# A change to a kernel

A Trainium2 kernel in Tile. Each change is traced through the code before it is run; then its result is given, and at the end why.

## The reference

~~~python
import numpy as np
def setup_inputs():
    batch, seq_len, d_model = (16, 2048, 256)
    return {'w': np.random.randn(d_model).astype(np.float32) * 0.1, 'u': np.random.randn(d_model).astype(np.float32), 'k': np.random.randn(batch, seq_len, d_model).astype(np.float32), 'v': np.random.randn(batch, seq_len, d_model).astype(np.float32)}
def reference(w: np.ndarray, u: np.ndarray, k: np.ndarray, v: np.ndarray) -> np.ndarray:
    batch, seq_len, d_model = k.shape
    output = np.zeros_like(v)
    for b in range(batch):
        aa = np.zeros(d_model, dtype=np.float32)
        bb = np.zeros(d_model, dtype=np.float32)
        pp = np.full(d_model, -1e+38, dtype=np.float32)
        for t in range(seq_len):
            kk = k[b, t, :].copy()
            vv = v[b, t, :].copy()
            ww = u + kk
            qq = np.maximum(pp, ww)
            e1 = np.exp(pp - qq)
            e2 = np.exp(ww - qq)
            output[b, t, :] = (e1 * aa + e2 * vv) / (e1 * bb + e2 + 1e-08)
            ww = pp - w + kk
            qq = np.maximum(ww, kk)
            e1 = np.exp(ww - qq)
            e2 = np.exp(kk - qq)
            aa = e1 * aa + e2 * vv
            bb = e1 * bb + e2
            pp = qq
    return output.astype(np.float32)
import numpy as _np_drawn
_drawn = setup_inputs
def setup_inputs():
    _np_drawn.random.seed(64133007)
    return _drawn()
~~~

## The kernel

This version passes the check below.

~~~python
from contextlib import ExitStack
import concourse.bass as bass
import concourse.tile as tile
from concourse import bass_utils, mybir
from concourse._compat import with_exitstack
F32 = mybir.dt.float32
F32R = mybir.dt.float32r
BF16 = mybir.dt.bfloat16
ALU = mybir.AluOpType
ACT = mybir.ActivationFunctionType
@with_exitstack
def kernel_body(
    ctx: ExitStack,
    tc: tile.TileContext,
    w: bass.AP,
    u: bass.AP,
    k: bass.AP,
    v: bass.AP,
    out: bass.AP,
):
    nc = tc.nc
    K = tc.keep_in_program_order
    PE, DVE, SC, POOL, SP = nc.tensor, nc.vector, nc.scalar, nc.gpsimd, nc.sync
    B, T, Dm = k.shape
    HS = 63
    TC = 2 * HS
    T0 = T % TC
    NST = T // TC
    D = 2 * Dm
    GB = T0
    NG = 3
    NK = 6
    AHEAD = 4
    LAG = 9
    RS = 2.0 ** -43
    LNRS = 43 * 0.6931471805599453
    CAP = 68.0
    consts = ctx.enter_context(tc.tile_pool(name="consts", bufs=1))
    kpool = ctx.enter_context(tc.tile_pool(name="kpool", bufs=1))
    vpool = ctx.enter_context(tc.tile_pool(name="vpool", bufs=NK))
    ezpool = ctx.enter_context(tc.tile_pool(name="ezpool", bufs=LAG + 2))
    opool = ctx.enter_context(tc.tile_pool(name="opool", bufs=3))
    small = ctx.enter_context(tc.tile_pool(name="small", bufs=2))
    psx = ctx.enter_context(tc.tile_pool(name="psx", bufs=1, space=bass.MemoryType.PSUM))
    psd = ctx.enter_context(tc.tile_pool(name="psd", bufs=1, space=bass.MemoryType.PSUM))
    psn = ctx.enter_context(tc.tile_pool(name="psn", bufs=1, space=bass.MemoryType.PSUM))
    pst = ctx.enter_context(tc.tile_pool(name="pst", bufs=1, space=bass.MemoryType.PSUM))
    w_row = w.unsqueeze(0)
    u_row = u.unsqueeze(0)
    K(SC.preload_act_table_set("natural_log_exp_and_others"))
    kts = [kpool.tile([128, 4, Dm], F32R, tag=f"kt{j}", name=f"kt{j}") for j in range(NK)]
    kth = [kpool.tile([128, 4, Dm], F32R, tag=f"kth{j}", name=f"kth{j}") for j in range(2)]
    vth = [kpool.tile([128, 4, Dm], BF16, tag=f"vth{j}", name=f"vth{j}") for j in range(2)]
    pairs = [("head", 0), ("head", 1)]
    for c in range(NST):
        for p in range(4):
            pairs.append((c, p))
    NP = len(pairs)
    kt_of, vt_of = {}, {}
    def const_rows(kt, r):
        for row, src in ((r, w_row), (r + 1, u_row)):
            K(POOL.dma_start(out=kt[row:row + 1, :, :],
                             in_=src.unsqueeze(1).broadcast_to([1, 4, Dm])))
    def load(n):
        c, p = pairs[n]
        if c == "head":
            kt, vt = kth[p], vth[p]
            if p == 1:
                K(DVE.memset(kt.bitcast(F32), 0.0))
                K(DVE.memset(vt, 0.0))
            for i in range(2 if p == 0 else 1):
                for g in range(NG):
                    b = 6 * (2 * p + i) + 2 * g
                    if b >= B:
                        continue
                    ks = k[b:b + 2, 0:T0, :].rearrange("n t d -> t n d")
                    vs = v[b:b + 2, 0:T0, :].rearrange("n t d -> t n d")
                    K(POOL.dma_start(out=kt[g * GB:(g + 1) * GB, 2 * i:2 * i + 2, :], in_=ks))
                    K(POOL.dma_start(out=vt[g * GB:(g + 1) * GB, 2 * i:2 * i + 2, :], in_=vs))
            const_rows(kt, NG * GB)
        else:
            t0 = T0 + c * TC
            m = n - 2
            kt = kts[m % NK]
            if m < NK:
                const_rows(kt, 0)
            vt = vpool.tile([128, 4, Dm], BF16, tag="vt", name="vt")
            ks = k[4 * p:4 * p + 4, t0:t0 + TC, :].rearrange("n t d -> t n d")
            vs = v[4 * p:4 * p + 4, t0:t0 + TC, :].rearrange("n t d -> t n d")
            K(POOL.dma_start(out=kt[2:2 + TC, :, :], in_=ks))
            K(POOL.dma_start(out=vt[0:TC, :, :], in_=vs))
        kt_of[n], vt_of[n] = kt, vt
    load(0)
    load(1)
    def build(name, fill, steps, dtypes):
        f = consts.tile([128, 128], F32, tag=f"{name}_f", name=f"{name}_f")
        K(POOL.memset(f, fill))
        steps(f)
        made = []
        for j, (dt, rows, scale) in enumerate(dtypes):
            t = consts.tile([128, 128], dt, tag=f"{name}_{j}", name=f"{name}_{j}")
            if scale == 1.0:
                K(DVE.tensor_copy(t, f))
            else:
                K(DVE.tensor_single_scalar(t, f, scale, op=ALU.mult))
            made.append(t)
        return made
    def select(ap, cmp, fill, base, cm, n, step):
        K(POOL.affine_select(out=ap, in_=ap, pattern=[[step, n]], compare_op=cmp,
                             fill=fill, base=base, channel_multiplier=cm))
    GE, NE = ALU.is_ge, ALU.not_equal
    NH = NG * GB
    def head_blocks(f):
        K(POOL.memset(f[0:GB, GB:128], 0.0))
        K(POOL.memset(f[GB:2 * GB, 2 * GB:128], 0.0))
    def nleh(f):
        select(f, GE, 0.0, -1, -1, 128, 1)
        head_blocks(f)
        K(POOL.memset(f[:, NH:128], 0.0))
        for g in range(NG):
            K(POOL.memset(f[g * GB:(g + 1) * GB, NH + g:NH + g + 1], 0.5))
        K(POOL.memset(f[NH:128, :], 0.0))
        K(POOL.iota(f[NH:NH + 1, 0:NH], pattern=[[0, NG], [1, GB]], base=1,
                    channel_multiplier=0, allow_small_or_imprecise_dtypes=True))
        K(POOL.memset(f[NH:NH + 1, NH:NH + NG], -0.5 * GB))
    def nlzh(f):
        select(f, GE, 0.0, -1, -1, 128, 1)
        select(f, NE, 1.0, 0, -1, 128, 1)
        head_blocks(f)
        K(POOL.memset(f[NH:128, :], 0.0))
        K(POOL.memset(f[NH:NH + 2, :], 1.0))
        K(POOL.iota(f[NH:NH + 1, 0:NH], pattern=[[0, NG], [1, GB]], base=0,
                    channel_multiplier=0, allow_small_or_imprecise_dtypes=True))
        K(POOL.memset(f[:, NH:128], 0.0))
    def lh(f):
        select(f, GE, 0.0, -1, -1, 128, 1)
        head_blocks(f)
        K(POOL.memset(f[:, NH:128], 0.0))
    def ident(f):
        select(f, NE, 1.0, 0, -1, 128, 1)
    def nle(f):
        select(f, GE, 0.0, 1, -1, 128, 1)
        K(POOL.memset(f[0:HS + 2, HS:TC], 0.0))
        K(POOL.memset(f[:, TC:128], 0.0))
        K(POOL.memset(f[:, TC + 1:128], 0.5))
        K(POOL.memset(f[0:HS + 2, TC:TC + 1], 0.5))
        K(POOL.memset(f[0:HS + 2, TC + 1:128], 0.0))
        K(POOL.memset(f[0:2, :], 0.0))
        K(POOL.iota(f[0:1, 0:TC], pattern=[[0, 2], [1, HS]], base=1,
                    channel_multiplier=0, allow_small_or_imprecise_dtypes=True))
        K(POOL.memset(f[0:1, TC:128], -0.5 * HS))
    def nlz(f):
        select(f, GE, 0.0, 1, -1, 128, 1)
        select(f, NE, 1.0, 2, -1, 128, 1)
        K(POOL.memset(f[0:HS + 2, HS:TC], 0.0))
        K(POOL.memset(f[0:2, :], 1.0))
        K(POOL.iota(f[0:1, 0:TC], pattern=[[0, 2], [1, HS]], base=0,
                    channel_multiplier=0, allow_small_or_imprecise_dtypes=True))
        K(POOL.memset(f[:, TC:128], 0.0))
    def lfull(f):
        select(f, GE, 0.0, -1, -1, 128, 1)
        K(POOL.memset(f[0:HS, HS:TC], 0.0))
        select(f[:, 0:HS], GE, 1.0, 125, -1, HS, 0)
        select(f[:, 0:HS], GE, 0.0, 126, -1, HS, 0)
        select(f[:, HS:TC], GE, 1.0, 126, -1, HS, 0)
        K(POOL.memset(f[:, TC:128], 0.0))
    ONE = (BF16, 128, 1.0)
    SCL = (BF16, 128, RS)
    (NLEh,) = build("nleh", -1.0, nleh, [(F32R, 128, 1.0)])
    (NLZh,) = build("nlzh", -1.0, nlzh, [(F32R, 128, 1.0)])
    (NLE,) = build("nle", -1.0, nle, [(F32R, 128, 1.0)])
    (NLZ,) = build("nlz", -1.0, nlz, [(F32R, 128, 1.0)])
    for n in range(2, 2 + AHEAD - 2):
        load(n)
    Id, IdN = build("ident", 0.0, ident, [ONE, SCL])
    Lh, LhN = build("lh", 1.0, lh, [ONE, SCL])
    Lf, LfN = build("lfull", 1.0, lfull, [ONE, SCL])
    OH = consts.tile([128, 256], BF16, tag="OH", name="OH")
    K(POOL.memset(OH, 0.0))
    K(POOL.memset(OH[:, 128 + 8:128 + 9], 1.0))
    K(POOL.memset(OH[0:64, 128:129], 1.0))
    K(POOL.affine_select(out=OH[:, 128:129], in_=OH[:, 128:129], pattern=[[0, 1]], compare_op=GE,
                         fill=0.0, base=HS - 1, channel_multiplier=-1))
    K(POOL.affine_select(out=OH[:, 136:137], in_=OH[:, 136:137], pattern=[[0, 1]], compare_op=GE,
                         fill=0.0, base=-HS, channel_multiplier=1))
    OHh = consts.tile([128, 256], BF16, tag="OHh", name="OHh")
    K(POOL.memset(OHh, 0.0))
    for g in range(NG):
        K(POOL.memset(OHh[g * GB:(g + 1) * GB, 128 + g:129 + g], 1.0))
    EZ, X_of = {}, {}
    def tiles_of(n):
        return 1 if pairs[n] == ("head", 1) else 2
    def logs(n):
        head = pairs[n][0] == "head"
        kr = NH + 2 if head else 128
        X = psx.tile([128, 2, 2, D], F32, tag="X", name="X")
        kt = kt_of[n].rearrange("p (i n) d -> p i (n d)", i=2)
        for q, m in enumerate((NLEh, NLZh) if head else (NLE, NLZ)):
            for i in range(tiles_of(n)):
                K(PE.matmul(X[:, q, i, :], m[0:kr, :], kt[0:kr, i, :], start=True, stop=True))
        X_of[n] = X
    def exps(n):
        ez = ezpool.tile([128, 4, 2, D], BF16, tag="ez", name="ez")
        EZ[n] = ez
        i = tiles_of(n)
        K(SC.activation(ez[:, 0:2, 0:i, :], X_of.pop(n)[:, :, 0:i, :], ACT.Exp))
    def times_v(n):
        ez = EZ[n]
        i = tiles_of(n)
        r = NH if pairs[n][0] == "head" else TC
        vt = vt_of[n].rearrange("p (i n) d -> p i (n d)", i=2)
        K(DVE.tensor_mul(ez[0:r, 2:4, 0:i, :], ez[0:r, 0:2, 0:i, :],
                         vt[0:r, 0:i, :].unsqueeze(1).broadcast_to([r, 2, i, D])))
    TOT, SUMS, FAC = {}, {}, {}
    def step_of(n):
        return -1 if n < 2 else (n - 2) // 4
    def last_of(c):
        return 1 if c < 0 else 4 * c + 5
    def sums(n):
        c = step_of(n)
        head = c < 0
        if n in (0,) or (not head and (n - 2) % 4 == 0):
            TOT[c] = pst.tile([128, D], F32, tag="tot", name="tot")
        tot = TOT[c]
        r = NH if head else TC
        first = n == 0 or (not head and (n - 2) % 4 == 0)
        for i in range(tiles_of(n)):
            for q in range(2):
                row = 16 * q + (3 * (2 * n + i) if head else 2 * ((n - 2) % 4) + i)
                oh = OHh if head else OH
                K(PE.matmul(tot, oh[0:r, 128 - row:256 - row], EZ[n][0:r, 2 * q, i, :],
                            start=first and i == 0 and q == 0,
                            stop=n == last_of(c) and i == tiles_of(n) - 1 and q == 1,
                            skip_group_check=True))
    def gather_factor(n):
        c = step_of(n)
        head = c < 0
        if n == 0 or (not head and (n - 2) % 4 == 0):
            FAC[c] = small.tile([64, 2, 64], BF16, tag="fac", name="fac")
        f = FAC[c]
        if head:
            for i in range(tiles_of(n)):
                g = 3 * (2 * n + i)
                e = min(g + 3, 8)
                for j in range(g, e):
                    K(SP.dma_start(out=f[8 * j:8 * j + 8, 0, :],
                                   in_=EZ[n][NH + j - g:NH + j - g + 1, 0, i, :].rearrange("o (x c) -> o x c", c=64)))
        else:
            p = (n - 2) % 4
            for h in range(2):
                K(SP.dma_start(out=f[16 * p:16 * p + 16, h, :],
                               in_=EZ[n][TC + h:TC + h + 1, 0, :, :].rearrange("o i (x c) -> o (i x) c", c=64)))
    def copy_sums(c):
        ts = small.tile([32, D], F32, tag="ts", name="ts")
        K(DVE.tensor_copy(ts, TOT.pop(c)[0:32, :]))
        t = small.tile([64, 2, 2, 64], F32, tag="tsum", name="tsum")
        for h in range(1 if c < 0 else 2):
            for q in range(2):
                r = 16 * q + 8 * h
                K(SP.dma_start(out=t[:, h, q, :], in_=ts[r:r + 8, :].rearrange("r (x c) -> r x c", c=64)))
        SUMS[c] = t
    st = {}
    def state_logs(c):
        lf = small.tile([64, 2, 64], F32, tag="lf", name="lf")
        H = 1 if c < 0 else 2
        K(SC.activation(lf[:, 0:H, :], FAC.pop(c)[:, 0:H, :], ACT.Ln))
        st[c, "lf"] = lf
    def state_offsets(c):
        lf = st.pop((c, "lf"))
        S = small.tile([64, 3, 64], F32, tag="S", name="S")
        ex = small.tile([64, 4, 64], F32, tag="ex", name="ex")
        if c < 0:
            K(DVE.tensor_copy(S[:, 2, :], lf[:, 0, :]))
            K(DVE.scalar_tensor_tensor(ex[:, 2, :], S[:, 2, :], 0.0, lf[:, 0, :], ALU.max, ALU.subtract))
        else:
            K(DVE.tensor_copy(S[:, 0, :], st.pop((c - 1, "S"))[:, 2, :]))
            for h in range(2):
                K(DVE.scalar_tensor_tensor(S[:, h + 1, :], S[:, h, :], 0.0, lf[:, h, :], ALU.max, ALU.add))
            K(DVE.tensor_scalar(ex[:, 0:2, :], S[:, 1:3, :], -1.0, 0.0, ALU.mult, ALU.max))
            K(DVE.scalar_tensor_tensor(ex[:, 2:4, :], S[:, 1:3, :], 0.0, lf, ALU.max, ALU.subtract))
        st[c, "S"] = S
        st[c, "ex"] = ex
    def state_weights(c):
        g = small.tile([64, 4, 64], F32, tag="g", name="g")
        sl = slice(2, 3) if c < 0 else slice(0, 4)
        K(SC.activation(g[:, sl, :], st.pop((c, "ex"))[:, sl, :], ACT.Exp, scale=-2.0))
        st[c, "g"] = g
    AB = {}
    def state_chain(c):
        g, t = st.pop((c, "g")), SUMS.pop(c)
        nxt = small.tile([64, 2, 2, 64], F32, tag="AB", name="AB")
        if c < 0:
            K(POOL.tensor_mul(nxt[:, 0], t[:, 0], g[:, 2:3, :].broadcast_to([64, 2, 64])))
        else:
            cur = AB[c]
            tb = small.tile([64, 2, 2, 64], F32, tag="tb", name="tb")
            K(POOL.tensor_mul(tb, t, g[:, 2:4, :].unsqueeze(2).broadcast_to([64, 2, 2, 64])))
            for h in range(2):
                dst = cur[:, 1] if h == 0 else nxt[:, 0]
                da = small.tile([64, 2, 64], F32, tag=f"da{h}", name=f"da{h}")
                K(POOL.tensor_mul(da, cur[:, h], g[:, h:h + 1, :].broadcast_to([64, 2, 64])))
                K(POOL.tensor_add(dst, da, tb[:, h]))
        AB[c + 1] = nxt
    def inject_logs(c):
        y = small.tile([64, 2, 64], F32, tag="y", name="y")
        K(SC.activation(y, AB[c][:, :, 0, :], ACT.Ln, scale=RS))
        st[c, "y"] = y
    def inject_min(c):
        m = small.tile([64, 2, 64], F32, tag="m", name="m")
        K(DVE.tensor_scalar(m, st.pop((c, "y")), -0.5, 0.5 * (CAP - LNRS), ALU.mult, ALU.add))
        m2 = small.tile([64, 2, 64], F32, tag="m2", name="m2")
        K(DVE.scalar_tensor_tensor(m2, st[c, "S"][:, 0:2, :], 0.0, m, ALU.max, ALU.min))
        st[c, "m"] = m2
    def inject_weights(c):
        f = small.tile([64, 2, 64], F32, tag="phi", name="phi")
        K(SC.activation(f, st.pop((c, "m")), ACT.Exp, scale=2.0))
        st[c, "phi"] = f
    def inject(c):
        f = st.pop((c, "phi"))
        ab = small.tile([64, 2, 2, 64], BF16, tag="ab16", name="ab16")
        K(POOL.tensor_mul(ab, AB.pop(c), f.unsqueeze(2).broadcast_to([64, 2, 2, 64])))
        for p in range(4):
            for h in range(2):
                for q in range(2):
                    K(SP.dma_start(out=EZ[2 + 4 * c + p][TC + h:TC + h + 1, 2 * q, :, :].rearrange(
                                       "o i (x c) -> o (i x) c", c=64),
                                   in_=ab[16 * p:16 * p + 16, h, q, :]))
    DEN, RD, OT = {}, {}, {}
    def den(n):
        head = pairs[n][0] == "head"
        rl, ri = (NH, NH) if head else (128, TC)
        d = psd.tile([128, 2, D], F32, tag="den", name="den")
        for m, r, q in (((Lh if head else Lf), rl, 0), (Id, ri, 1)):
            for i in range(tiles_of(n)):
                K(PE.matmul(d[:, i, :], m[0:r, :], EZ[n][0:r, q, i, :], start=q == 0, stop=q == 1,
                            skip_group_check=True))
        DEN[n] = d
    def recip(n):
        r = NH if pairs[n][0] == "head" else TC
        i = tiles_of(n)
        l = opool.tile([128, 2, D], F32, tag="lnd", name="lnd")
        K(SC.activation(l[0:r, 0:i, :], DEN.pop(n)[0:r, 0:i, :], ACT.Ln, scale=RS))
        rd = opool.tile([128, 2, D], F32, tag="rd", name="rd")
        K(SC.activation(rd[0:r, 0:i, :], l[0:r, 0:i, :], ACT.Exp, scale=-1.0))
        RD[n] = rd
        OT[n] = opool.tile([128, 4, Dm], F32, tag="ot", name="ot")
    NUM = {}
    def num(n, i):
        if i >= tiles_of(n):
            return
        head = pairs[n][0] == "head"
        rl, ri = (NH, NH) if head else (128, TC)
        d = psn.tile([128, D], F32, tag="num", name="num")
        for m, r, q in (((LhN if head else LfN), rl, 2), (IdN, ri, 3)):
            K(PE.matmul(d, m[0:r, :], EZ[n][0:r, q, i, :], start=q == 2, stop=q == 3,
                        skip_group_check=True))
        NUM[n, i] = d
    def mult(n, i):
        if i >= tiles_of(n):
            return
        r = NH if pairs[n][0] == "head" else TC
        o = OT[n].rearrange("p (i n) d -> p i (n d)", i=2)
        K(DVE.tensor_mul(o[0:r, i, :], NUM.pop((n, i))[0:r, :], RD[n][0:r, i, :]))
    def store(n):
        c, p = pairs[n]
        o = OT.pop(n)
        RD.pop(n)
        EZ.pop(n)
        if c == "head":
            for i in range(tiles_of(n)):
                for g in range(NG):
                    b = 6 * (2 * p + i) + 2 * g
                    if b < B:
                        K(SP.dma_start(out=out[b:b + 2, 0:T0, :].rearrange("n t d -> t n d"),
                                       in_=o[g * GB:(g + 1) * GB, 2 * i:2 * i + 2, :]))
        else:
            t0 = T0 + c * TC
            K(SP.dma_start(out=out[4 * p:4 * p + 4, t0:t0 + TC, :].rearrange("n t d -> t n d"),
                           in_=o[0:TC, :, :]))
    later = {}
    for c in range(-1, NST):
        s = last_of(c)
        for slot, where, f in ((s + 1, "exp", state_logs), (s + 1, "mid", state_offsets),
                               (s + 1, "dve", copy_sums), (s + 1, "act", state_weights),
                               (s + 2, "pool", state_chain),
                               (s + 3, "exp", inject_logs), (s + 3, "mid", inject_min),
                               (s + 3, "act", inject_weights), (s + 4, "pool", inject)):
            if c < 0 and f in (inject_logs, inject_min, inject_weights, inject):
                continue
            later.setdefault((slot, where), []).append((f, c))
    def small_work(n, where):
        for f, c in later.pop((n, where), []):
            f(c)
    for n in range(NP + LAG + 1):
        q, qp = n - LAG, n - LAG - 1
        if 4 <= n + AHEAD < NP:
            load(n + AHEAD)
        if n < NP:
            logs(n)
        if 0 <= qp < NP:
            num(qp, 0)
        if n < NP:
            exps(n)
            gather_factor(n)
        small_work(n, "exp")
        small_work(n, "pool")
        if 0 <= q < NP:
            den(q)
        if 0 <= qp < NP:
            mult(qp, 0)
            num(qp, 1)
            mult(qp, 1)
            store(qp)
        small_work(n, "mid")
        if 0 < n <= NP:
            sums(n - 1)
        if n < NP:
            times_v(n)
        if 0 <= q < NP:
            recip(q)
        small_work(n, "dve")
        small_work(n, "act")
    assert not later
_INS = ['w', 'u', 'k', 'v']
_OUTS = [((16, 2048, 256), 'float32')]
def kernel(**inputs):
    import numpy as _np
    import concourse.bacc as _bacc
    import concourse.tile as _tile
    from concourse import mybir as _mybir
    from concourse.bass_utils import run_bass_kernel_spmd as _run
    nc = _bacc.Bacc("TRN2", target_bir_lowering=False, num_devices=1)
    arrays, args = {}, []
    for name in _INS:
        a = _np.ascontiguousarray(inputs[name])
        if a.dtype.kind in "iu":
            a = a.astype(_np.int64)
        arrays[f"in_{name}_dram"] = a
        args.append(nc.dram_tensor(f"in_{name}_dram", a.shape, _mybir.dt.from_np(a.dtype), kind="ExternalInput").ap())
    for i, (shape, dtype) in enumerate(_OUTS):
        dt = _mybir.dt.from_np(_np.dtype(dtype))
        args.append(nc.dram_tensor(f"out_{i}_dram", shape, dt, kind="ExternalOutput").ap())
    with _tile.TileContext(nc) as tc:
        kernel_body(tc, *args)
    r = _run(nc, [arrays], core_ids=[0])
    got = tuple(r.results[0][f"out_{i}_dram"] for i in range(len(_OUTS)))
    return got[0]
~~~

## The check

Each version is built for the chip and then run in the instruction-level simulator with its race detector on. The run must end, and the outputs must be finite and agree with the reference within bounds. A version can fail by a data race, a semaphore race, a deadlock, NaN or inf, wrong values, a read of memory that it has not written, or a refusal by the build. The simulator fills memory that was never written with NaN and refuses most reads of bytes that still belong to an earlier tile. Tile gives a tile its slot at its first write; tiles of one tag take their slots in the order in which the code first writes them, while other ready work may be reordered; a deadlock over slots is found when the kernel is built. The race detector takes semaphore waits and drains, with what follows from them, as order. Queue order serves between TensorE's matmuls and transposes, except in the row-tile case below; on another engine it does not order a compute instruction's write after an earlier compute instruction's read, whatever the distance. It also counts as data races, when nothing orders them, two engines on one PSUM bank and 32-partition quadrant, reads included; two matmuls from different row tiles of one tiling mode into one bank and quadrant; and two Pool instructions in which different Q7 cores both read or both write the same 16 partitions, the cores being counted from each operand's start partition. A wait on an engine's compute instruction covers its earlier compute instructions. Most reads of SBUF or PSUM bytes last written under another tensor's name are refused, padding included.

## Change 1, to the kernel above

~~~diff
--- before.py
+++ after.py
@@ -29,229 +29,225 @@
     D = 2 * Dm
     GB = T0
     NG = 3
-    NK = 6
-    AHEAD = 4
+    NH = NG * GB
+    AHEAD = 2
     LAG = 9
     RS = 2.0 ** -43
     LNRS = 43 * 0.6931471805599453
     CAP = 68.0
     consts = ctx.enter_context(tc.tile_pool(name="consts", bufs=1))
-    kpool = ctx.enter_context(tc.tile_pool(name="kpool", bufs=1))
-    vpool = ctx.enter_context(tc.tile_pool(name="vpool", bufs=NK))
-    ezpool = ctx.enter_context(tc.tile_pool(name="ezpool", bufs=LAG + 2))
-    opool = ctx.enter_context(tc.tile_pool(name="opool", bufs=3))
+    kpool = ctx.enter_context(tc.tile_pool(name="kpool", bufs=3))
+    vpool = ctx.enter_context(tc.tile_pool(name="vpool", bufs=2))
+    vbpool = ctx.enter_context(tc.tile_pool(name="vbpool", bufs=2))
+    ezpool = ctx.enter_context(tc.tile_pool(name="ezpool", bufs=6))
+    rpool = ctx.enter_context(tc.tile_pool(name="rpool", bufs=3))
+    opool = ctx.enter_context(tc.tile_pool(name="opool", bufs=2))
     small = ctx.enter_context(tc.tile_pool(name="small", bufs=2))
+    tiny = ctx.enter_context(tc.tile_pool(name="tiny", bufs=1))
     psx = ctx.enter_context(tc.tile_pool(name="psx", bufs=1, space=bass.MemoryType.PSUM))
     psd = ctx.enter_context(tc.tile_pool(name="psd", bufs=1, space=bass.MemoryType.PSUM))
     psn = ctx.enter_context(tc.tile_pool(name="psn", bufs=1, space=bass.MemoryType.PSUM))
     pst = ctx.enter_context(tc.tile_pool(name="pst", bufs=1, space=bass.MemoryType.PSUM))
-    w_row = w.unsqueeze(0)
-    u_row = u.unsqueeze(0)
     K(SC.preload_act_table_set("natural_log_exp_and_others"))
-    kts = [kpool.tile([128, 4, Dm], F32R, tag=f"kt{j}", name=f"kt{j}") for j in range(NK)]
-    kth = [kpool.tile([128, 4, Dm], F32R, tag=f"kth{j}", name=f"kth{j}") for j in range(2)]
-    vth = [kpool.tile([128, 4, Dm], BF16, tag=f"vth{j}", name=f"vth{j}") for j in range(2)]
     pairs = [("head", 0), ("head", 1)]
     for c in range(NST):
         for p in range(4):
             pairs.append((c, p))
     NP = len(pairs)
-    kt_of, vt_of = {}, {}
-    def const_rows(kt, r):
-        for row, src in ((r, w_row), (r + 1, u_row)):
-            K(POOL.dma_start(out=kt[row:row + 1, :, :],
-                             in_=src.unsqueeze(1).broadcast_to([1, 4, Dm])))
-    def load(n):
-        c, p = pairs[n]
-        if c == "head":
-            kt, vt = kth[p], vth[p]
-            if p == 1:
-                K(DVE.memset(kt.bitcast(F32), 0.0))
-                K(DVE.memset(vt, 0.0))
-            for i in range(2 if p == 0 else 1):
+    kr_of, vr_of = {}, {}
+    def is_head(n):
+        return n < 2
+    def tiles_of(n):
+        return 1 if n == 1 else 2
+    def head_view(x, g):
+        ni = 3 if g < 2 else 2
+        return ni, bass.AP(tensor=x.tensor, offset=x.offset + 2 * g * T * Dm,
+                           ap=[[Dm, GB], [6 * T * Dm, ni], [T * Dm, 2], [1, Dm]])
+    def load(G):
+        kr = kpool.tile([128, 8, Dm], F32, tag="kr", name="kr")
+        vr = vpool.tile([128, 8, Dm], F32, tag="vr", name="vr")
+        if G == 0:
+            K(DVE.memset(kr[64:96, 4:6, :], 0.0))
+            K(DVE.memset(vr[64:96, 4:6, :], 0.0))
+            for t, x, eng in ((kr, k, SP), (vr, v, SC)):
                 for g in range(NG):
-                    b = 6 * (2 * p + i) + 2 * g
-                    if b >= B:
-                        continue
-                    ks = k[b:b + 2, 0:T0, :].rearrange("n t d -> t n d")
-                    vs = v[b:b + 2, 0:T0, :].rearrange("n t d -> t n d")
-                    K(POOL.dma_start(out=kt[g * GB:(g + 1) * GB, 2 * i:2 * i + 2, :], in_=ks))
-                    K(POOL.dma_start(out=vt[g * GB:(g + 1) * GB, 2 * i:2 * i + 2, :], in_=vs))
-            const_rows(kt, NG * GB)
+                    ni, src = head_view(x, g)
+                    K(eng.dma_start(out=t[g * GB:(g + 1) * GB, 0:2 * ni, :].rearrange(
+                        "t (i n) d -> t i n d", n=2), in_=src))
         else:
+            c, p = pairs[2 * G]
             t0 = T0 + c * TC
-            m = n - 2
-            kt = kts[m % NK]
-            if m < NK:
-                const_rows(kt, 0)
-            vt = vpool.tile([128, 4, Dm], BF16, tag="vt", name="vt")
-            ks = k[4 * p:4 * p + 4, t0:t0 + TC, :].rearrange("n t d -> t n d")
-            vs = v[4 * p:4 * p + 4, t0:t0 + TC, :].rearrange("n t d -> t n d")
-            K(POOL.dma_start(out=kt[2:2 + TC, :, :], in_=ks))
-            K(POOL.dma_start(out=vt[0:TC, :, :], in_=vs))
-        kt_of[n], vt_of[n] = kt, vt
+            for t, x in ((kr, k), (vr, v)):
+                K(POOL.dma_start(out=t[0:TC, :, :],
+                                 in_=x[4 * p:4 * p + 8, t0:t0 + TC, :].rearrange("n t d -> t n d")))
+        kr_of[G], vr_of[G] = kr, vr
+    Wt = consts.tile([128, Dm], F32, tag="Wt", name="Wt")
+    crow = opool.tile([128, 8, Dm], F32, tag="ot", name="crow")[:, 0:4, :]
+    K(DVE.memset(crow[96:128], 0.0))
     load(0)
-    load(1)
-    def build(name, fill, steps, dtypes):
-        f = consts.tile([128, 128], F32, tag=f"{name}_f", name=f"{name}_f")
-        K(POOL.memset(f, fill))
-        steps(f)
-        made = []
-        for j, (dt, rows, scale) in enumerate(dtypes):
-            t = consts.tile([128, 128], dt, tag=f"{name}_{j}", name=f"{name}_{j}")
-            if scale == 1.0:
-                K(DVE.tensor_copy(t, f))
-            else:
-                K(DVE.tensor_single_scalar(t, f, scale, op=ALU.mult))
-            made.append(t)
-        return made
+    K(SP.dma_start(out=Wt, in_=bass.AP(tensor=w.tensor, offset=w.offset, ap=[[0, 128], list(w.ap[0])])))
+    for r, x in ((NH, w), (NH + 1, u), (TC, w), (TC + 1, u)):
+        K(SP.dma_start(out=crow[r:r + 1, :, :], in_=bass.AP(
+            tensor=x.tensor, offset=x.offset, ap=[[0, 1], [0, 4], list(x.ap[0])])))
+    M1 = consts.tile([128, 128], F32, tag="M1", name="M1")
+    I1 = consts.tile([128, 128], F32, tag="I1", name="I1")
+    cc = consts.tile([128, 8], F32, tag="cc", name="cc")
+    GE, NE = ALU.is_ge, ALU.not_equal
     def select(ap, cmp, fill, base, cm, n, step):
         K(POOL.affine_select(out=ap, in_=ap, pattern=[[step, n]], compare_op=cmp,
                              fill=fill, base=base, channel_multiplier=cm))
-    GE, NE = ALU.is_ge, ALU.not_equal
-    NH = NG * GB
+    K(POOL.memset(M1, -1.0))
+    select(M1, GE, 0.0, -1, -1, 128, 1)
+    K(POOL.memset(I1, 0.0))
+    select(I1, NE, 1.0, 0, -1, 128, 1)
+    K(POOL.memset(cc, 0.0))
+    for j, r in enumerate((NH, NH + 1, TC, TC + 1)):
+        select(cc[:, j:j + 1], NE, 1.0, r, -1, 1, 0)
+    K(POOL.memset(cc[:, 4:5], 0.5))
+    select(cc[:, 4:5], GE, 0.0, -HS, 1, 1, 0)
+    select(cc[:, 4:5], GE, 0.0, TC - 1, -1, 1, 0)
+    load(1)
+    load(2)
+    def matrix(name, dt):
+        return consts.tile([128, 128], dt, tag=name, name=name)
+    def fill(ap, value):
+        K(DVE.memset(ap.bitcast(F32) if ap.dtype == F32R else ap, value))
     def head_blocks(f):
-        K(POOL.memset(f[0:GB, GB:128], 0.0))
-        K(POOL.memset(f[GB:2 * GB, 2 * GB:128], 0.0))
-    def nleh(f):
-        select(f, GE, 0.0, -1, -1, 128, 1)
-        head_blocks(f)
-        K(POOL.memset(f[:, NH:128], 0.0))
+        fill(f[0:GB, GB:NH], 0.0)
+        fill(f[GB:2 * GB, 2 * GB:NH], 0.0)
+    NLEh, NLZh = matrix("NLEh", F32R), matrix("NLZh", F32R)
+    K(DVE.tensor_scalar(NLEh[:, 0:NH], M1[:, 0:NH], cc[:, 0:1], None, ALU.add))
+    head_blocks(NLEh)
+    fill(NLEh[:, NH:128], 0.0)
+    for g in range(NG):
+        fill(NLEh[g * GB:(g + 1) * GB, NH + g:NH + g + 1], 0.5)
+    K(DVE.tensor_add(cc[:, 5:6], cc[:, 0:1], cc[:, 1:2]))
+    K(DVE.scalar_tensor_tensor(NLZh[:, 0:NH], M1[:, 0:NH], cc[:, 5:6], I1[:, 0:NH], ALU.add, ALU.add))
+    head_blocks(NLZh)
+    fill(NLZh[:, NH:128], 0.0)
+    kms = [consts.tile([128, 4, Dm], F32R, tag=f"km{j}", name=f"km{j}") for j in range(2)]
+    kmh = [consts.tile([128, 4, Dm], F32R, tag=f"kmh{j}", name=f"kmh{j}") for j in range(2)]
+    for t in kmh:
+        K(DVE.tensor_copy(t[NH:NH + 2, :, :], crow[NH:NH + 2, :, :]))
+    def more_matrices():
+        NLE, NLZ = matrix("NLE", F32R), matrix("NLZ", F32R)
+        K(DVE.tensor_scalar(NLE[:, 0:TC], M1[:, 0:TC], cc[:, 2:3], None, ALU.add))
+        fill(NLE[0:HS, HS:TC], 0.0)
+        fill(NLE[:, TC:TC + 1], 0.0)
+        fill(NLE[0:HS, TC:TC + 1], 0.5)
+        K(DVE.tensor_copy(NLE[:, TC + 1:128], cc[:, 4:5]))
+        K(DVE.tensor_add(cc[:, 6:7], cc[:, 2:3], cc[:, 3:4]))
+        K(DVE.scalar_tensor_tensor(NLZ[:, 0:TC], M1[:, 0:TC], cc[:, 6:7], I1[:, 0:TC], ALU.add, ALU.add))
+        fill(NLZ[0:HS, HS:TC], 0.0)
+        fill(NLZ[:, TC:128], 0.0)
+        for t in kms:
+            K(DVE.tensor_copy(t[96:128, :, :], crow[96:128, :, :]))
+        OHh = consts.tile([128, 256], BF16, tag="OHh", name="OHh")
+        fill(OHh, 0.0)
         for g in range(NG):
-            K(POOL.memset(f[g * GB:(g + 1) * GB, NH + g:NH + g + 1], 0.5))
-        K(POOL.memset(f[NH:128, :], 0.0))
-        K(POOL.iota(f[NH:NH + 1, 0:NH], pattern=[[0, NG], [1, GB]], base=1,
-                    channel_multiplier=0, allow_small_or_imprecise_dtypes=True))
-        K(POOL.memset(f[NH:NH + 1, NH:NH + NG], -0.5 * GB))
-    def nlzh(f):
-        select(f, GE, 0.0, -1, -1, 128, 1)
-        select(f, NE, 1.0, 0, -1, 128, 1)
-        head_blocks(f)
-        K(POOL.memset(f[NH:128, :], 0.0))
-        K(POOL.memset(f[NH:NH + 2, :], 1.0))
-        K(POOL.iota(f[NH:NH + 1, 0:NH], pattern=[[0, NG], [1, GB]], base=0,
-                    channel_multiplier=0, allow_small_or_imprecise_dtypes=True))
-        K(POOL.memset(f[:, NH:128], 0.0))
-    def lh(f):
-        select(f, GE, 0.0, -1, -1, 128, 1)
-        head_blocks(f)
-        K(POOL.memset(f[:, NH:128], 0.0))
-    def ident(f):
-        select(f, NE, 1.0, 0, -1, 128, 1)
-    def nle(f):
-        select(f, GE, 0.0, 1, -1, 128, 1)
-        K(POOL.memset(f[0:HS + 2, HS:TC], 0.0))
-        K(POOL.memset(f[:, TC:128], 0.0))
-        K(POOL.memset(f[:, TC + 1:128], 0.5))
-        K(POOL.memset(f[0:HS + 2, TC:TC + 1], 0.5))
-        K(POOL.memset(f[0:HS + 2, TC + 1:128], 0.0))
-        K(POOL.memset(f[0:2, :], 0.0))
-        K(POOL.iota(f[0:1, 0:TC], pattern=[[0, 2], [1, HS]], base=1,
-                    channel_multiplier=0, allow_small_or_imprecise_dtypes=True))
-        K(POOL.memset(f[0:1, TC:128], -0.5 * HS))
-    def nlz(f):
-        select(f, GE, 0.0, 1, -1, 128, 1)
-        select(f, NE, 1.0, 2, -1, 128, 1)
-        K(POOL.memset(f[0:HS + 2, HS:TC], 0.0))
-        K(POOL.memset(f[0:2, :], 1.0))
-        K(POOL.iota(f[0:1, 0:TC], pattern=[[0, 2], [1, HS]], base=0,
-                    channel_multiplier=0, allow_small_or_imprecise_dtypes=True))
-        K(POOL.memset(f[:, TC:128], 0.0))
-    def lfull(f):
-        select(f, GE, 0.0, -1, -1, 128, 1)
-        K(POOL.memset(f[0:HS, HS:TC], 0.0))
-        select(f[:, 0:HS], GE, 1.0, 125, -1, HS, 0)
-        select(f[:, 0:HS], GE, 0.0, 126, -1, HS, 0)
-        select(f[:, HS:TC], GE, 1.0, 126, -1, HS, 0)
-        K(POOL.memset(f[:, TC:128], 0.0))
-    ONE = (BF16, 128, 1.0)
-    SCL = (BF16, 128, RS)
-    (NLEh,) = build("nleh", -1.0, nleh, [(F32R, 128, 1.0)])
-    (NLZh,) = build("nlzh", -1.0, nlzh, [(F32R, 128, 1.0)])
-    (NLE,) = build("nle", -1.0, nle, [(F32R, 128, 1.0)])
-    (NLZ,) = build("nlz", -1.0, nlz, [(F32R, 128, 1.0)])
-    for n in range(2, 2 + AHEAD - 2):
-        load(n)
-    Id, IdN = build("ident", 0.0, ident, [ONE, SCL])
-    Lh, LhN = build("lh", 1.0, lh, [ONE, SCL])
-    Lf, LfN = build("lfull", 1.0, lfull, [ONE, SCL])
-    OH = consts.tile([128, 256], BF16, tag="OH", name="OH")
-    K(POOL.memset(OH, 0.0))
-    K(POOL.memset(OH[:, 128 + 8:128 + 9], 1.0))
-    K(POOL.memset(OH[0:64, 128:129], 1.0))
-    K(POOL.affine_select(out=OH[:, 128:129], in_=OH[:, 128:129], pattern=[[0, 1]], compare_op=GE,
-                         fill=0.0, base=HS - 1, channel_multiplier=-1))
-    K(POOL.affine_select(out=OH[:, 136:137], in_=OH[:, 136:137], pattern=[[0, 1]], compare_op=GE,
-                         fill=0.0, base=-HS, channel_multiplier=1))
-    OHh = consts.tile([128, 256], BF16, tag="OHh", name="OHh")
-    K(POOL.memset(OHh, 0.0))
-    for g in range(NG):
-        K(POOL.memset(OHh[g * GB:(g + 1) * GB, 128 + g:129 + g], 1.0))
-    EZ, X_of = {}, {}
-    def tiles_of(n):
-        return 1 if pairs[n] == ("head", 1) else 2
+            fill(OHh[g * GB:(g + 1) * GB, 128 + g:129 + g], 1.0)
+        OH = consts.tile([128, 256], BF16, tag="OH", name="OH")
+        fill(OH, 0.0)
+        fill(OH[0:HS, 128:129], 1.0)
+        fill(OH[:, 136:137], 1.0)
+        fill(OH[0:HS, 136:137], 0.0)
+        Id, IdN, Lh, LhN, Lf, LfN = [matrix(x, BF16) for x in ("Id", "IdN", "Lh", "LhN", "Lf", "LfN")]
+        K(DVE.tensor_copy(Id, I1))
+        K(DVE.tensor_single_scalar(IdN, I1, RS, op=ALU.mult))
+        for t, s in ((Lh, 1.0), (LhN, RS)):
+            K(DVE.tensor_single_scalar(t, M1, -s, op=ALU.mult))
+            head_blocks(t)
+            fill(t[:, NH:128], 0.0)
+        Lx = matrix("Lx", F32)
+        K(DVE.tensor_scalar(Lx, M1, -1.0, None, ALU.mult))
+        fill(Lx[0:HS, HS:TC], 0.0)
+        K(DVE.tensor_scalar(Lx[:, 0:HS], Lx[:, 0:HS], cc[:, 2:3], None, ALU.add))
+        K(DVE.tensor_scalar(Lx[:, HS:TC], Lx[:, HS:TC], cc[:, 3:4], None, ALU.add))
+        fill(Lx[:, TC:128], 0.0)
+        K(DVE.tensor_copy(Lf, Lx))
+        K(DVE.tensor_single_scalar(LfN, Lx, RS, op=ALU.mult))
+        return NLE, NLZ, OHh, OH, Id, IdN, Lh, LhN, Lf, LfN
+    EZ, X_of, KM = {}, {}, {}
+    def minus_w(n):
+        r = NH if is_head(n) else TC
+        km = kmh[n] if is_head(n) else kms[n % 2]
+        i = 2 * tiles_of(n)
+        j = 4 * (n % 2)
+        K(POOL.tensor_sub(km[0:r, 0:i, :], kr_of[n // 2][0:r, j:j + i, :],
+                          Wt[0:r, :].unsqueeze(1).broadcast_to([r, i, Dm])))
+        KM[n] = km
     def logs(n):
-        head = pairs[n][0] == "head"
-        kr = NH + 2 if head else 128
+        kr = NH + 2 if is_head(n) else 128
         X = psx.tile([128, 2, 2, D], F32, tag="X", name="X")
-        kt = kt_of[n].rearrange("p (i n) d -> p i (n d)", i=2)
-        for q, m in enumerate((NLEh, NLZh) if head else (NLE, NLZ)):
+        km = KM.pop(n).rearrange("p (i n) d -> p i (n d)", i=2)
+        for q, m in enumerate((NLEh, NLZh) if is_head(n) else (NLE, NLZ)):
             for i in range(tiles_of(n)):
-                K(PE.matmul(X[:, q, i, :], m[0:kr, :], kt[0:kr, i, :], start=True, stop=True))
+                K(PE.matmul(X[:, q, i, :], m[0:kr, :], km[0:kr, i, :], start=True, stop=True))
         X_of[n] = X
+    def ez_of(n):
+        j = 2 * (n % 2)
+        return EZ[n // 2][:, :, j:j + tiles_of(n), :]
     def exps(n):
-        ez = ezpool.tile([128, 4, 2, D], BF16, tag="ez", name="ez")
-        EZ[n] = ez
+        if n % 2 == 0:
+            EZ[n // 2] = ezpool.tile([128, 4, 4, D], BF16, tag="ez", name="ez")
         i = tiles_of(n)
-        K(SC.activation(ez[:, 0:2, 0:i, :], X_of.pop(n)[:, :, 0:i, :], ACT.Exp))
+        K(SC.activation(ez_of(n)[:, 0:2], X_of.pop(n)[:, :, 0:i, :], ACT.Exp))
+    VB = {}
+    def cast_v(n):
+        r = NH if is_head(n) else TC
+        i = 2 * tiles_of(n)
+        j = 4 * (n % 2)
+        vb = vbpool.tile([128, 4, Dm], BF16, tag="vb", name="vb")
+        K(DVE.tensor_copy(vb[0:r, 0:i, :], vr_of[n // 2][0:r, j:j + i, :]))
+        VB[n] = vb
     def times_v(n):
-        ez = EZ[n]
+        ez = ez_of(n)
         i = tiles_of(n)
-        r = NH if pairs[n][0] == "head" else TC
-        vt = vt_of[n].rearrange("p (i n) d -> p i (n d)", i=2)
-        K(DVE.tensor_mul(ez[0:r, 2:4, 0:i, :], ez[0:r, 0:2, 0:i, :],
-                         vt[0:r, 0:i, :].unsqueeze(1).broadcast_to([r, 2, i, D])))
+        r = NH if is_head(n) else TC
+        vb = VB.pop(n).rearrange("p (i n) d -> p i (n d)", i=2)
+        K(DVE.tensor_mul(ez[0:r, 2:4], ez[0:r, 0:2],
+                         vb[0:r, 0:i, :].unsqueeze(1).broadcast_to([r, 2, i, D])))
     TOT, SUMS, FAC = {}, {}, {}
     def step_of(n):
         return -1 if n < 2 else (n - 2) // 4
+    def first_of(c):
+        return 0 if c < 0 else 4 * c + 2
     def last_of(c):
         return 1 if c < 0 else 4 * c + 5
     def sums(n):
         c = step_of(n)
         head = c < 0
-        if n in (0,) or (not head and (n - 2) % 4 == 0):
+        if n == first_of(c):
             TOT[c] = pst.tile([128, D], F32, tag="tot", name="tot")
-        tot = TOT[c]
         r = NH if head else TC
-        first = n == 0 or (not head and (n - 2) % 4 == 0)
         for i in range(tiles_of(n)):
             for q in range(2):
                 row = 16 * q + (3 * (2 * n + i) if head else 2 * ((n - 2) % 4) + i)
                 oh = OHh if head else OH
-                K(PE.matmul(tot, oh[0:r, 128 - row:256 - row], EZ[n][0:r, 2 * q, i, :],
-                            start=first and i == 0 and q == 0,
+                K(PE.matmul(TOT[c], oh[0:r, 128 - row:256 - row], ez_of(n)[0:r, 2 * q, i, :],
+                            start=n == first_of(c) and i == 0 and q == 0,
                             stop=n == last_of(c) and i == tiles_of(n) - 1 and q == 1,
                             skip_group_check=True))
-    def gather_factor(n):
-        c = step_of(n)
+    def gather_factors(n):
+        if n % 2 == 0:
+            return
+        c, G = step_of(n), n // 2
         head = c < 0
-        if n == 0 or (not head and (n - 2) % 4 == 0):
+        if c not in FAC:
             FAC[c] = small.tile([64, 2, 64], BF16, tag="fac", name="fac")
         f = FAC[c]
         if head:
-            for i in range(tiles_of(n)):
-                g = 3 * (2 * n + i)
-                e = min(g + 3, 8)
-                for j in range(g, e):
-                    K(SP.dma_start(out=f[8 * j:8 * j + 8, 0, :],
-                                   in_=EZ[n][NH + j - g:NH + j - g + 1, 0, i, :].rearrange("o (x c) -> o x c", c=64)))
+            for i in range(3):
+                e = min(3 * i + 3, 8)
+                K(SP.dma_start(out=f[24 * i:8 * e, 0, :],
+                               in_=EZ[G][NH:NH + e - 3 * i, 0, i, :].rearrange("r (x c) -> r x c", c=64)))
         else:
-            p = (n - 2) % 4
+            p = 32 * ((n - 2) % 4 // 2)
             for h in range(2):
-                K(SP.dma_start(out=f[16 * p:16 * p + 16, h, :],
-                               in_=EZ[n][TC + h:TC + h + 1, 0, :, :].rearrange("o i (x c) -> o (i x) c", c=64)))
+                K(SP.dma_start(out=f[p:p + 32, h, :],
+                               in_=EZ[G][TC + h:TC + h + 1, 0, :, :].rearrange("o i (x c) -> o (i x) c", c=64)))
     def copy_sums(c):
-        ts = small.tile([32, D], F32, tag="ts", name="ts")
+        ts = tiny.tile([32, D], F32, tag="ts", name="ts")
         K(DVE.tensor_copy(ts, TOT.pop(c)[0:32, :]))
         t = small.tile([64, 2, 2, 64], F32, tag="tsum", name="tsum")
         for h in range(1 if c < 0 else 2):
@@ -261,14 +257,14 @@
         SUMS[c] = t
     st = {}
     def state_logs(c):
-        lf = small.tile([64, 2, 64], F32, tag="lf", name="lf")
+        lf = tiny.tile([64, 2, 64], F32, tag="lf", name="lf")
         H = 1 if c < 0 else 2
         K(SC.activation(lf[:, 0:H, :], FAC.pop(c)[:, 0:H, :], ACT.Ln))
         st[c, "lf"] = lf
     def state_offsets(c):
         lf = st.pop((c, "lf"))
         S = small.tile([64, 3, 64], F32, tag="S", name="S")
-        ex = small.tile([64, 4, 64], F32, tag="ex", name="ex")
+        ex = tiny.tile([64, 4, 64], F32, tag="ex", name="ex")
         if c < 0:
             K(DVE.tensor_copy(S[:, 2, :], lf[:, 0, :]))
             K(DVE.scalar_tensor_tensor(ex[:, 2, :], S[:, 2, :], 0.0, lf[:, 0, :], ALU.max, ALU.subtract))
@@ -281,7 +277,7 @@
         st[c, "S"] = S
         st[c, "ex"] = ex
     def state_weights(c):
-        g = small.tile([64, 4, 64], F32, tag="g", name="g")
+        g = tiny.tile([64, 4, 64], F32, tag="g", name="g")
         sl = slice(2, 3) if c < 0 else slice(0, 4)
         K(SC.activation(g[:, sl, :], st.pop((c, "ex"))[:, sl, :], ACT.Exp, scale=-2.0))
         st[c, "g"] = g
@@ -293,90 +289,88 @@
             K(POOL.tensor_mul(nxt[:, 0], t[:, 0], g[:, 2:3, :].broadcast_to([64, 2, 64])))
         else:
             cur = AB[c]
-            tb = small.tile([64, 2, 2, 64], F32, tag="tb", name="tb")
+            tb = tiny.tile([64, 2, 2, 64], F32, tag="tb", name="tb")
             K(POOL.tensor_mul(tb, t, g[:, 2:4, :].unsqueeze(2).broadcast_to([64, 2, 2, 64])))
             for h in range(2):
                 dst = cur[:, 1] if h == 0 else nxt[:, 0]
-                da = small.tile([64, 2, 64], F32, tag=f"da{h}", name=f"da{h}")
+                da = tiny.tile([64, 2, 64], F32, tag=f"da{h}", name=f"da{h}")
                 K(POOL.tensor_mul(da, cur[:, h], g[:, h:h + 1, :].broadcast_to([64, 2, 64])))
                 K(POOL.tensor_add(dst, da, tb[:, h]))
         AB[c + 1] = nxt
     def inject_logs(c):
-        y = small.tile([64, 2, 64], F32, tag="y", name="y")
+        y = tiny.tile([64, 2, 64], F32, tag="y", name="y")
         K(SC.activation(y, AB[c][:, :, 0, :], ACT.Ln, scale=RS))
         st[c, "y"] = y
     def inject_min(c):
-        m = small.tile([64, 2, 64], F32, tag="m", name="m")
+        m = tiny.tile([64, 2, 64], F32, tag="m", name="m")
         K(DVE.tensor_scalar(m, st.pop((c, "y")), -0.5, 0.5 * (CAP - LNRS), ALU.mult, ALU.add))
-        m2 = small.tile([64, 2, 64], F32, tag="m2", name="m2")
+        m2 = tiny.tile([64, 2, 64], F32, tag="m2", name="m2")
         K(DVE.scalar_tensor_tensor(m2, st[c, "S"][:, 0:2, :], 0.0, m, ALU.max, ALU.min))
         st[c, "m"] = m2
     def inject_weights(c):
-        f = small.tile([64, 2, 64], F32, tag="phi", name="phi")
+        f = tiny.tile([64, 2, 64], F32, tag="phi", name="phi")
         K(SC.activation(f, st.pop((c, "m")), ACT.Exp, scale=2.0))
         st[c, "phi"] = f
     def inject(c):
         f = st.pop((c, "phi"))
         ab = small.tile([64, 2, 2, 64], BF16, tag="ab16", name="ab16")
         K(POOL.tensor_mul(ab, AB.pop(c), f.unsqueeze(2).broadcast_to([64, 2, 2, 64])))
-        for p in range(4):
+        for j in range(2):
             for h in range(2):
-                for q in range(2):
-                    K(SP.dma_start(out=EZ[2 + 4 * c + p][TC + h:TC + h + 1, 2 * q, :, :].rearrange(
-                                       "o i (x c) -> o (i x) c", c=64),
-                                   in_=ab[16 * p:16 * p + 16, h, q, :]))
-    DEN, RD, OT = {}, {}, {}
+                K(SP.dma_start(out=EZ[1 + 2 * c + j][TC + h:TC + h + 1, 0:3:2, :, :].rearrange(
+                                   "o q i (x c) -> o (i x) q c", c=64),
+                               in_=ab[32 * j:32 * j + 32, h, :, :]))
+    DEN, RD, OT, NUM = {}, {}, {}, {}
     def den(n):
-        head = pairs[n][0] == "head"
-        rl, ri = (NH, NH) if head else (128, TC)
+        rl, ri = (NH, NH) if is_head(n) else (128, TC)
         d = psd.tile([128, 2, D], F32, tag="den", name="den")
-        for m, r, q in (((Lh if head else Lf), rl, 0), (Id, ri, 1)):
+        for m, r, q in (((Lh if is_head(n) else Lf), rl, 0), (Id, ri, 1)):
             for i in range(tiles_of(n)):
-                K(PE.matmul(d[:, i, :], m[0:r, :], EZ[n][0:r, q, i, :], start=q == 0, stop=q == 1,
+                K(PE.matmul(d[:, i, :], m[0:r, :], ez_of(n)[0:r, q, i, :], start=q == 0, stop=q == 1,
                             skip_group_check=True))
         DEN[n] = d
     def recip(n):
-        r = NH if pairs[n][0] == "head" else TC
+        r = NH if is_head(n) else TC
         i = tiles_of(n)
-        l = opool.tile([128, 2, D], F32, tag="lnd", name="lnd")
-        K(SC.activation(l[0:r, 0:i, :], DEN.pop(n)[0:r, 0:i, :], ACT.Ln, scale=RS))
-        rd = opool.tile([128, 2, D], F32, tag="rd", name="rd")
-        K(SC.activation(rd[0:r, 0:i, :], l[0:r, 0:i, :], ACT.Exp, scale=-1.0))
+        rd = rpool.tile([128, 2, D], F32, tag="rd", name="rd")
+        K(SC.activation(rd[0:r, 0:i, :], DEN.pop(n)[0:r, 0:i, :], ACT.Ln, scale=RS))
+        K(SC.activation(rd[0:r, 0:i, :], rd[0:r, 0:i, :], ACT.Exp, scale=-1.0))
         RD[n] = rd
-        OT[n] = opool.tile([128, 4, Dm], F32, tag="ot", name="ot")
-    NUM = {}
     def num(n, i):
         if i >= tiles_of(n):
             return
-        head = pairs[n][0] == "head"
-        rl, ri = (NH, NH) if head else (128, TC)
+        rl, ri = (NH, NH) if is_head(n) else (128, TC)
         d = psn.tile([128, D], F32, tag="num", name="num")
-        for m, r, q in (((LhN if head else LfN), rl, 2), (IdN, ri, 3)):
-            K(PE.matmul(d, m[0:r, :], EZ[n][0:r, q, i, :], start=q == 2, stop=q == 3,
+        for m, r, q in (((LhN if is_head(n) else LfN), rl, 2), (IdN, ri, 3)):
+            K(PE.matmul(d, m[0:r, :], ez_of(n)[0:r, q, i, :], start=q == 2, stop=q == 3,
                         skip_group_check=True))
         NUM[n, i] = d
     def mult(n, i):
         if i >= tiles_of(n):
             return
-        r = NH if pairs[n][0] == "head" else TC
-        o = OT[n].rearrange("p (i n) d -> p i (n d)", i=2)
-        K(DVE.tensor_mul(o[0:r, i, :], NUM.pop((n, i))[0:r, :], RD[n][0:r, i, :]))
+        if n % 2 == 0 and i == 0:
+            OT[n // 2] = opool.tile([128, 8, Dm], F32, tag="ot", name="ot")
+        r = NH if is_head(n) else TC
+        o = OT[n // 2].rearrange("p (i n) d -> p i (n d)", n=2)
+        K(DVE.tensor_mul(o[0:r, 2 * (n % 2) + i, :], NUM.pop((n, i))[0:r, :], RD[n][0:r, i, :]))
     def store(n):
-        c, p = pairs[n]
-        o = OT.pop(n)
         RD.pop(n)
-        EZ.pop(n)
-        if c == "head":
-            for i in range(tiles_of(n)):
-                for g in range(NG):
-                    b = 6 * (2 * p + i) + 2 * g
-                    if b < B:
-                        K(SP.dma_start(out=out[b:b + 2, 0:T0, :].rearrange("n t d -> t n d"),
-                                       in_=o[g * GB:(g + 1) * GB, 2 * i:2 * i + 2, :]))
+        if n % 2 == 0:
+            return
+        G = n // 2
+        o = OT.pop(G)
+        EZ.pop(G)
+        if G == 0:
+            for g in range(NG):
+                ni, dst = head_view(out, g)
+                K(SP.dma_start(out=dst, in_=o[g * GB:(g + 1) * GB, 0:2 * ni, :].rearrange(
+                    "t (i n) d -> t i n d", n=2)))
         else:
+            c, p = pairs[2 * G]
             t0 = T0 + c * TC
-            K(SP.dma_start(out=out[4 * p:4 * p + 4, t0:t0 + TC, :].rearrange("n t d -> t n d"),
-                           in_=o[0:TC, :, :]))
+            for a, b in ((0, 112), (112, TC)):
+                K(SP.dma_start(out=out[4 * p:4 * p + 8, t0 + a:t0 + b, :].rearrange("n t d -> t n d"),
+                               in_=o[a:b, :, :]))
     later = {}
     for c in range(-1, NST):
         s = last_of(c)
@@ -391,17 +385,22 @@
     def small_work(n, where):
         for f, c in later.pop((n, where), []):
             f(c)
+    minus_w(0)
     for n in range(NP + LAG + 1):
         q, qp = n - LAG, n - LAG - 1
-        if 4 <= n + AHEAD < NP:
-            load(n + AHEAD)
+        if n % 2 == 0 and 3 <= n // 2 + AHEAD < NP // 2:
+            load(n // 2 + AHEAD)
         if n < NP:
             logs(n)
+        if n == 0:
+            NLE, NLZ, OHh, OH, Id, IdN, Lh, LhN, Lf, LfN = more_matrices()
+        if n + 1 < NP:
+            minus_w(n + 1)
         if 0 <= qp < NP:
             num(qp, 0)
         if n < NP:
             exps(n)
-            gather_factor(n)
+            gather_factors(n)
         small_work(n, "exp")
         small_work(n, "pool")
         if 0 <= q < NP:
@@ -415,6 +414,7 @@
         if 0 < n <= NP:
             sums(n - 1)
         if n < NP:
+            cast_v(n)
             times_v(n)
         if 0 <= q < NP:
             recip(q)
~~~

### Trace

1. Hunks in order.
 - Constants and pools: `NH` = 96, `AHEAD` = 2 (now counted in pair groups); kr 3 slots, vr 2, vb 2, ez 6, rd 3, ot 2; a one-slot `tiny` pool.
 - `load(G)`: one kr and one vr tile of [128, 8, 256] F32 per group of two n; head DMAs on SP and SC, all others on POOL. `load(0)`, `load(1)`, `load(2)` come before the loop.
 - Constants: `Wt`, `crow` (tag ot), `M1`, `I1`, `cc`, matrices built on DVE, w and u rows at 96/97 for the head and moved to 126/127 for the rest.
 - `minus_w` (POOL) writes `km`; `cast_v` (DVE) reads vr.
 - `EZ` covers two n; factor gather, inject and store are merged. `recip` works in place, `inject` uses `0:3:2`.
 - Small tags ts, lf, ex, g, tb, da, y, m, m2, phi drop to one slot.
 - Loop: `minus_w(0)` before it, load on even n, `more_matrices()` at n=0, `minus_w(n+1)` after logs.

2. Numbers: T0 = 2048 - 16·126 = 32, NST = 16, NP = 66, D = 512. Space in bytes per partition: kr 3·8192 = 24576, vr 16384, vb 4096, ez 6·16384 = 98304, rd 12288, ot 16384, together 172032. consts: Wt 1024, M1 and I1 1024, cc 32, four F32R matrices 2048, km tiles 16384, OH and OHh 1024, six BF16 matrices 1536, Lx 512, together 23584. small: 2·(256+1024+768+1024+512) = 7168. tiny: 2048+512+1024+1024+1024+512+512+4·512 = 8704. Total 211488 against about 208 KiB. It fits, with about 1,300 to spare. The Trainium skill's SBUF page gives 224 KiB less 16 KiB of descriptor scratch, marked approximate.

3. Does the matrix algebra survive subtracting w first? The old exponent was -sum_{j<t} k_j + (t+1)w. The new one is -sum_{j<t}(k_j - w) + 1·w, the same. Row 96 gets its 1 from `cc[:, 0:1]`, since `M1[96, c]` is 0 for c < 96. NLZ: diagonal k_t - w, plus w, plus u, plus t·w: equal. Factor columns: 0.5·sum(k - w) equals the old -0.5·GB and -0.5·HS terms. `Lx` puts 1 at row 126 for columns 0:63 and at row 127 for 63:126, as `lfull` did. Every column of every matrix is written.

4. Is any head byte unwritten? Group g=2 has ni = 2, so rows 64:96 blocks 4:6 have no DMA. `K(DVE.memset(kr[64:96, 4:6, :], 0.0))` and its vr twin fill them. `crow[96:128]` is zeroed before four row DMAs, and kms rows 126 and 127 come from it while `minus_w` writes only 0:126. DVE starts are 0, 32, 64 and 96.

5. ez slots: `EZ[G]` is first written at n=2G and last read by num at n=2G+11; `EZ[G+6]` is first written at 2G+12. For step c, factors are complete at n=4c+5 and `state_logs` runs at 4c+6. Inject runs at 4c+9, and the first den of that step at 4c+11. Indices match: j selects n=2+4c+2j, rows 32j to 32j+31.

6. kr slots: load(G+2) at n=2G takes the slot of kr(G-1), whose last reader `minus_w(2G-1)` was issued at n=2G-2. That lies earlier in the program, so the slot can be released.

7. vr slots: who frees the slot for vr(2)? `vpool` has bufs=2, so vr(0) and vr(1) take both. The pre-loop `load(2)` first-writes vr(2) with `K(POOL.dma_start(out=t[0:TC, :, :], ...))`, which needs vr(0) released. The readers of vr(0) are `cast_v(0)` at n=0 and `cast_v(1)` at n=1, both later in program order.

8. Can those readers run while POOL waits? Every instruction is wrapped in `K = tc.keep_in_program_order`, taken here by its name as fixed order per engine.
 - POOL: load(2)'s vr DMA, then `minus_w(0)`.
 - PE: `logs(0)` reads `KM[0]`, written by `minus_w(0)`.
 - SC: `exps(0)` reads X from `logs(0)`.
 - DVE: `times_v(0)` reads ez from `exps(0)`, and `cast_v(1)` follows it on DVE.
 - Release of vr(0) needs `cast_v(1)`.
 - The vr(2) DMA needs that release, and `minus_w(0)` stands behind the DMA.

 The chain closes on itself. The Trainium skill's DMA page says DMA engines do not wait on semaphores; the wait sits on the issuing sequencer. With the order fixed per engine by `K`, the POOL queue itself is held.

9. Could another place open the cycle? Moving `minus_w(0)` ahead of the vr(2) write, or `cast_v(1)` ahead of `times_v(0)`, would, and both sides are under K. The head vr(0) loads use SC, but that does not change the reader. `cast_v(0)` alone can run, as it needs only the DMA; vr(0) is still held by its blocks 4:6, read by `cast_v(1)`.

10. Middle trip, n=20, G=10: load(12) needs the slot of vr(10), read by `cast_v(20)` and `cast_v(21)`. At n=21 DVE first has `mult(11, 0)`, fed by `num(11, 0)`, which PE holds behind `logs(21)`. That needs `minus_w(21)`, which sits on POOL behind load(12). The same cycle exists there, so the startup case is not an isolated one. In the last trips loads stop at group 32, issued at n=60, also short of one slot.

11. Did the earlier version have this shape? It loaded vt(n+4) with 6 slots, over vt(n-2), already read by `times_v(n-2)`. Every slot was free at its program point, so it never tested an order running backwards.

12. Remaining slots, briefly: rd is written at n and read at n+1, with 3 slots; ot(G) spans 2G+10 to 2G+11; crow is read only at the start. g is written at s+1 and read at s+2. S with two slots is last needed at 4c+10, and S(c+2) is written at 4c+14. vb is used within one trip. None adds a cycle.

13. Weighing: the one fault found is the vr slot cycle. It arises on the third group, before any output, on every schedule that keeps POOL and DVE in written order. A slot deadlock is found at build time, ahead of anything the simulator could report. The remaining doubt is how strictly `keep_in_program_order` binds POOL, and the printed lines do not define it. The forecast is a deadlock over the vr slots.

Verdict before the run: it deadlocks (chance of passing: 14 in 100).

### Result

The version deadlocked.

~~~text
DeadlockException: Deadlock detected!
Tile vr_143 (needed by I-145, InstDMACopy from kernel.py::81) is waiting for a slot of tag 'vr' (without tag= or offset=, a tile's tag is its name) of pool 'vpool' (bufs=2); all of that tag's slots are held by vr_139, vr_99.
If the tiles on a line above must be live at the same time, raise bufs= for their tag or give some of them another tag.
  line 443, in kernel: with _tile.TileContext(nc) as tc:
~~~

## Why change 1 failed

Another version passed the same check. Against the failing version (the hunks that bear on the fault; 7 others are left out):

~~~diff
--- before.py
+++ after.py
@@ -107,7 +106,6 @@
     select(cc[:, 4:5], GE, 0.0, -HS, 1, 1, 0)
     select(cc[:, 4:5], GE, 0.0, TC - 1, -1, 1, 0)
     load(1)
-    load(2)
     def matrix(name, dt):
         return consts.tile([128, 128], dt, tag=name, name=name)
     def fill(ap, value):
@@ -388,8 +387,6 @@
     minus_w(0)
     for n in range(NP + LAG + 1):
         q, qp = n - LAG, n - LAG - 1
-        if n % 2 == 0 and 3 <= n // 2 + AHEAD < NP // 2:
-            load(n // 2 + AHEAD)
         if n < NP:
             logs(n)
         if n == 0:
@@ -415,6 +412,8 @@
             sums(n - 1)
         if n < NP:
             cast_v(n)
+            if n % 2 == 1 and n // 2 + AHEAD < NP // 2:
+                load(n // 2 + AHEAD)
             times_v(n)
         if 0 <= q < NP:
             recip(q)
~~~

`vpool` has `bufs=2`, and `load(0)`, `load(1)` and `load(2)` are all written before the loop. The third needs the vr slot of `load(0)`, whose last reader is `cast_v(1)`. The POOL DMA that first writes the third tile stands ahead of `minus_w(0)`. `logs(0)` needs `minus_w(0)`, `exps(0)` needs `logs(0)`, and `times_v(0)` needs `exps(0)`. `cast_v(1)` follows `times_v(0)` on DVE. With each engine kept in written order by `K`, the release waits on work queued behind the waiting DMA.

The message names `vr_143`, needed by I-145, with `vr_139` and `vr_99` holding both slots. By their numbering these are likely groups 2, 1 and 0. The rule about first writes and slots is the check's. The order under `K` is inferred from its name and fits the message.

The repair deletes the early `load(2)` and the load at the top of even trips. It issues `load(n // 2 + AHEAD)` after `cast_v(n)` on odd n. At n=1 that load follows `cast_v(1)`, and `minus_w(0)` to `minus_w(2)` are already ahead of it on POOL. Each later load likewise follows both readers of its slot, so the cycle is cured with `bufs=2` unchanged.

On a chip. The build stops while the instructions are being ordered, so no program exists and nothing reaches a chip.

The trace in hindsight. Steps 7 and 8 decided it. The byte total of 211488 and the index ranges of step 5 hold. So does the second cycle of step 10: at n=20 `load(12)` stands ahead of `minus_w(21)`, which `logs(21)`, `num(11, 0)`, `mult(11, 0)` and `cast_v(21)` need in turn. That one was not run; the passing version lacks it, because its load follows `cast_v` on odd trips. Step 8 rested on a guess about `keep_in_program_order`, and the message agrees with it. Step 1 lists the `0:3:2` inject DMA, but no later step tests its access pattern. This result leaves that open.

To carry over. When a change cuts a pool's slots or moves a prefetch earlier, find the last reader of the slot that each load reuses. Then follow back that reader's inputs and, where the order is fixed, the work queued ahead of it on its own engine, and check that none is queued behind the load on its issuing engine, at the start and in a middle trip.
